# A change to a kernel

A Trainium2 kernel in Tile. Each change is traced through the code before it is run; then its result is given, and at the end why.

## The reference

~~~python
import math
import jax, jax.numpy as jnp
from jax import lax
import numpy as np
D_MODEL = 1024
BATCH = 1
SEQ = 1024
DEPTH = 1
CHUNK = 64
Q_BLOCK = 128
GLA_HEADS = 4
GLA_DK = 128
GLA_DV = 256
GLA_LOWRANK = 16
GLA_GATE_TEMP = 16.0
MLA_HEADS = 8
MLA_Q_LORA = 384
MLA_KV_LORA = 256
MLA_NOPE = 128
MLA_ROPE = 64
MLA_V = 128
ROPE_THETA = 10000.0
D_FF = ((8 * D_MODEL // 3 + 255) // 256) * 256
NORM_EPS = 1e-6
IN_SPLITS = (
    GLA_HEADS * GLA_DK,
    GLA_HEADS * GLA_DK,
    GLA_HEADS * GLA_DV,
    GLA_HEADS * GLA_DV,
    GLA_LOWRANK,
    MLA_Q_LORA,
    MLA_KV_LORA,
    MLA_ROPE,
)
D_IN = sum(IN_SPLITS)
GLA_WIDTH = GLA_HEADS * GLA_DV
MLA_WIDTH = MLA_HEADS * MLA_V
kernel_name = "hybrid_gla_mla_gated_sandwich_block"
def rms_norm(x, g):
    xf = x.astype(jnp.float32)
    y = xf * lax.rsqrt(jnp.mean(xf * xf, axis=-1, keepdims=True) + NORM_EPS)
    return (y * g.astype(jnp.float32)).astype(x.dtype)
def rope_tables(positions):
    inv_freq = 1.0 / (ROPE_THETA ** (jnp.arange(0, MLA_ROPE, 2, dtype=jnp.float32) / MLA_ROPE))
    ang = positions.astype(jnp.float32)[..., None] * inv_freq
    return jnp.cos(ang), jnp.sin(ang)
def apply_rope(x, cos, sin):
    half = x.shape[-1] // 2
    x1 = x[..., :half].astype(jnp.float32)
    x2 = x[..., half:].astype(jnp.float32)
    out = jnp.concatenate([x1 * cos - x2 * sin, x2 * cos + x1 * sin], axis=-1)
    return out.astype(x.dtype)
def gla_branch(h_q, h_k, h_v, h_g, h_a, w_a2, b_a2, gla_norm):
    B, S, _ = h_q.shape
    n_chunks = S // CHUNK
    f32 = jnp.float32
    q = h_q.reshape(B, S, GLA_HEADS, GLA_DK).astype(f32) * (GLA_DK ** -0.5)
    k = h_k.reshape(B, S, GLA_HEADS, GLA_DK).astype(f32)
    v = h_v.reshape(B, S, GLA_HEADS, GLA_DV).astype(f32)
    log_a = jax.nn.log_sigmoid((h_a @ w_a2 + b_a2).astype(f32)) / GLA_GATE_TEMP
    log_a = log_a.reshape(B, S, GLA_HEADS, GLA_DK)
    def to_chunks(t):
        return t.reshape(B, n_chunks, CHUNK, GLA_HEADS, t.shape[-1]).transpose(1, 0, 3, 2, 4)
    q, k, v, log_a = to_chunks(q), to_chunks(k), to_chunks(v), to_chunks(log_a)
    b = jnp.cumsum(log_a, axis=3)
    b_end = b[:, :, :, -1:, :]
    k_dec = k * jnp.exp(b_end - b)
    chunk_decay = jnp.exp(b_end[:, :, :, 0, :])
    def step(state, inp):
        qc, kc, vc, dc = inp
        state = dc[..., None] * state + jnp.einsum('bhck,bhcv->bhkv', kc, vc)
        out = jnp.einsum('bhck,bhkv->bhcv', qc, state)
        return state, out
    state0 = jnp.zeros((B, GLA_HEADS, GLA_DK, GLA_DV), f32)
    _, o = lax.scan(step, state0, (q, k_dec, v, chunk_decay))
    o = o.transpose(1, 0, 3, 2, 4).reshape(B, S, GLA_HEADS, GLA_DV)
    o = rms_norm(o, gla_norm)
    g = h_g.reshape(B, S, GLA_HEADS, GLA_DV).astype(f32)
    o = o * jax.nn.silu(g)
    return o.reshape(B, S, GLA_WIDTH).astype(h_q.dtype)
def mla_branch(c_q, c_kv, k_pe, cos, sin, q_norm, w_uq, kv_norm, w_ukv):
    B, S, _ = c_q.shape
    q = (rms_norm(c_q, q_norm) @ w_uq).reshape(B, S, MLA_HEADS, MLA_NOPE + MLA_ROPE)
    q_nope = q[..., :MLA_NOPE]
    q_pe = apply_rope(q[..., MLA_NOPE:], cos[:, :, None, :], sin[:, :, None, :])
    kv = (rms_norm(c_kv, kv_norm) @ w_ukv).reshape(B, S, MLA_HEADS, MLA_NOPE + MLA_V)
    k_nope = kv[..., :MLA_NOPE]
    v = kv[..., MLA_NOPE:]
    k_pe = apply_rope(k_pe, cos, sin)
    scale = (MLA_NOPE + MLA_ROPE) ** -0.5
    n_blocks = S // Q_BLOCK
    def blocks(t):
        return t.reshape(B, n_blocks, Q_BLOCK, MLA_HEADS, t.shape[-1]).transpose(1, 0, 2, 3, 4)
    key_chunk = jnp.arange(S) // CHUNK
    def attend(args):
        qn_b, qp_b, blk = args
        s = (jnp.einsum('bqhd,bkhd->bhqk', qn_b, k_nope)
             + jnp.einsum('bqhr,bkr->bhqk', qp_b, k_pe)).astype(jnp.float32) * scale
        q_chunk = (blk * Q_BLOCK + jnp.arange(Q_BLOCK)) // CHUNK
        mask = key_chunk[None, :] <= q_chunk[:, None]
        s = jnp.where(mask[None, None], s, -jnp.inf)
        p = jax.nn.softmax(s, axis=-1).astype(v.dtype)
        return jnp.einsum('bhqk,bkhd->bqhd', p, v)
    o = lax.map(attend, (blocks(q_nope), blocks(q_pe), jnp.arange(n_blocks)))
    return o.transpose(1, 0, 2, 3, 4).reshape(B, S, MLA_WIDTH)
def setup_inputs(seed: int = 0) -> dict:
    key = jax.random.key(seed)
    ks = jax.random.split(key, 24)
    f32 = jnp.float32
    def w(k, shape, fan_in):
        return jax.random.normal(k, shape, f32) * (fan_in ** -0.5)
    def gain(k, dim):
        return 1.0 + 0.02 * jax.random.normal(k, (DEPTH, dim), f32)
    x = jax.random.normal(ks[0], (BATCH, SEQ, D_MODEL), f32)
    offsets = jax.random.randint(ks[1], (BATCH, 1), 0, 4096, dtype=jnp.int32)
    positions = offsets + jnp.arange(SEQ, dtype=jnp.int32)[None, :]
    return {
        "x": x,
        "positions": positions,
        "pre_mix_norm": gain(ks[2], D_MODEL),
        "w_in": w(ks[3], (DEPTH, D_MODEL, D_IN), D_MODEL),
        "w_a2": w(ks[4], (DEPTH, GLA_LOWRANK, GLA_HEADS * GLA_DK), GLA_LOWRANK),
        "b_a2": 0.1 * jax.random.normal(ks[5], (DEPTH, GLA_HEADS * GLA_DK), f32),
        "gla_norm": gain(ks[6], GLA_DV),
        "w_o_gla": w(ks[7], (DEPTH, GLA_WIDTH, D_MODEL), GLA_WIDTH),
        "q_norm": gain(ks[8], MLA_Q_LORA),
        "w_uq": w(ks[9], (DEPTH, MLA_Q_LORA, MLA_HEADS * (MLA_NOPE + MLA_ROPE)), MLA_Q_LORA),
        "kv_norm": gain(ks[10], MLA_KV_LORA),
        "w_ukv": w(ks[11], (DEPTH, MLA_KV_LORA, MLA_HEADS * (MLA_NOPE + MLA_V)), MLA_KV_LORA),
        "w_o_mla": w(ks[12], (DEPTH, MLA_WIDTH, D_MODEL), MLA_WIDTH),
        "w_gate": w(ks[13], (DEPTH, D_MODEL, 2 * D_MODEL), D_MODEL),
        "b_gate": 0.02 * jax.random.normal(ks[14], (DEPTH, 2 * D_MODEL), f32),
        "w_out": w(ks[15], (DEPTH, D_MODEL, D_MODEL), D_MODEL),
        "post_mix_norm": gain(ks[16], D_MODEL),
        "pre_ffn_norm": gain(ks[17], D_MODEL),
        "w_ffn_gate": w(ks[18], (DEPTH, D_MODEL, D_FF), D_MODEL),
        "w_ffn_up": w(ks[19], (DEPTH, D_MODEL, D_FF), D_MODEL),
        "w_ffn_down": w(ks[20], (DEPTH, D_FF, D_MODEL), D_FF),
        "post_ffn_norm": gain(ks[21], D_MODEL),
    }
def reference(x, positions, pre_mix_norm, w_in, w_a2, b_a2, gla_norm, w_o_gla,
              q_norm, w_uq, kv_norm, w_ukv, w_o_mla, w_gate, b_gate, w_out,
              post_mix_norm, pre_ffn_norm, w_ffn_gate, w_ffn_up, w_ffn_down,
              post_ffn_norm):
    cos, sin = rope_tables(positions)
    split_points = list(np.cumsum(IN_SPLITS)[:-1])
    for l in range(DEPTH):
        h = rms_norm(x, pre_mix_norm[l])
        proj = h @ w_in[l]
        h_q, h_k, h_v, h_g, h_a, c_q, c_kv, k_pe = jnp.split(proj, split_points, axis=-1)
        y_a = gla_branch(h_q, h_k, h_v, h_g, h_a, w_a2[l], b_a2[l], gla_norm[l]) @ w_o_gla[l]
        y_b = mla_branch(c_q, c_kv, k_pe, cos, sin, q_norm[l], w_uq[l], kv_norm[l], w_ukv[l]) @ w_o_mla[l]
        gates = jax.nn.sigmoid(h @ w_gate[l] + b_gate[l])
        g_a, g_b = jnp.split(gates, 2, axis=-1)
        mixed = (g_a * y_a + g_b * y_b) @ w_out[l]
        x = x + rms_norm(mixed, post_mix_norm[l])
        h = rms_norm(x, pre_ffn_norm[l])
        f = (jax.nn.silu(h @ w_ffn_gate[l]) * (h @ w_ffn_up[l])) @ w_ffn_down[l]
        x = x + rms_norm(f, post_ffn_norm[l])
    return x
_drawn_inputs = setup_inputs
def setup_inputs(seed=0):
    import zlib
    import numpy as np
    out = dict(_drawn_inputs(seed))
    spreads = {}
    factors = {'gla_norm': 27.216,
     'q_norm': 8.0,
     'kv_norm': 8.0,
     'b_gate': 8.0,
     'post_mix_norm': 3.474,
     'pre_ffn_norm': 3.449,
     'post_ffn_norm': 16.398,
     'b_a2': 3.849}
    for name, (base, spread) in spreads.items():
        noise = np.random.default_rng([zlib.crc32(name.encode()), seed]).standard_normal(out[name].shape)
        drawn = base * np.exp(spread * noise) if base else spread * noise
        out[name] = __import__('jax').numpy.asarray(drawn.astype(out[name].dtype))
    for name, factor in factors.items():
        out[name] = (out[name] * factor).astype(out[name].dtype)
    return out
~~~

## The kernel

This version passes the check below. Parts that the changes do not touch are left out, as marked.

~~~python
import math
from contextlib import ExitStack
import concourse.bass as bass
import concourse.tile as tile
from concourse import mybir
F32 = mybir.dt.float32
F32R = mybir.dt.float32r
I32 = mybir.dt.int32
AF = mybir.ActivationFunctionType
ALU = mybir.AluOpType
AX = mybir.AxisListType
PSUM = bass.MemoryType.PSUM
DRAM = bass.MemoryType.DRAM
P = 128
D = 1024
KD = D // P
S = 1024
NT = S // P
H2 = 512
HEADS_A = 4
DV = 256
HEADS_B = 8
CQ = 3
CKV = 2
NOPE = 128
ROPE = 64
DFF = 2816
KF = DFF // P
KH = KF // 2
EPS = 1e-6
MASKED = -3.0e38
INV_FREQ_BITS = [
# ... lines 33 to 37 left out
G_PRE, G_PM, G_PF, G_PO, G_Q, G_KV, G_GLA, G_BG, G_INV, G_ONE = 0, 8, 16, 24, 32, 35, 37, 39, 55, 56
G_N = 57
C_ID, C_ONES, C_REV, C_CH = 0, 128, 256, 384
C_N = 414
NU = 34
NH = 13
NRAW = 7
NW = 7
NPRE = 16
HPRE = 14
def body(tc, a, out):
    nc = tc.nc
    act, dve, pe, pool, dma = nc.scalar, nc.vector, nc.tensor, nc.gpsimd, nc.sync.dma_start
    ctx = ExitStack()
    cp = ctx.enter_context(tc.tile_pool(name="cp", bufs=1))
    sp = ctx.enter_context(tc.tile_pool(name="sp", bufs=1))
    pp = ctx.enter_context(tc.tile_pool(name="pp", bufs=1, space=PSUM))
    dp = ctx.enter_context(tc.tile_pool(name="dp", bufs=1, space=DRAM))
    cnt = [0]
    def nm(s):
        cnt[0] += 1
        return f"{s}_{cnt[0]}"
    def U(shape, dt=F32, name="u"):
        return sp.tile(shape, dt, tag="u", name=nm(name), bufs=NU)
    def Hf(name="h", dt=F32, shape=(P, H2)):
        return sp.tile(list(shape), dt, tag="h", name=nm(name), bufs=NH)
    def A(shape=(P, 2, H2), name="pA"):
        return pp.tile(list(shape), F32, tag="A", name=nm(name), bufs=2)
    def B(shape=(P, H2), name="pB"):
        return pp.tile(list(shape), F32, tag="B", name=nm(name), bufs=4)
    def A1(name):
        return A(name=name)[:, 0]
    def tiny(n, name="ty"):
        return sp.tile([P, n], F32, tag="tiny", name=nm(name), bufs=16)
    def mm(o, l, r, start, stop, skip=False):
        pe.matmul(o, l, r, start=start, stop=stop, skip_group_check=skip)
    def mm3(o, l, r, first, last, skip=False):
        mm(o, l[0], r[0], first, False, skip)
        mm(o, l[0], r[1], False, False, skip)
        mm(o, l[1], r[0], False, last, skip)
    def split(src, h, l):
        act.copy(h, src)
        dve.tensor_tensor(l, src, h.bitcast(F32), op=ALU.subtract)
    def wraw(src):
        n = src.shape[-1]
        raw = sp.tile([P, H2], F32, tag="raw", name=nm("raw"), bufs=NRAW)[:, :n]
        dma(raw, src)
        return raw
    def wop(src):
        n = src.shape[-1]
        h = sp.tile([P, H2], F32R, tag="wh", name=nm("wh"), bufs=NW)[:, :n]
        l = sp.tile([P, H2], F32R, tag="wl", name=nm("wl"), bufs=NW)[:, :n]
        split(src, h, l)
        return h, l
    def wload(src, n=P):
        res = []
        w = src.shape[-1]
        for c in range(0, w, H2):
            e = min(w, c + H2)
            h, l = wop(wraw(src[:, c:e]))
            for k in range((e - c) // n):
                res.append((h[:, k * n:(k + 1) * n], l[:, k * n:(k + 1) * n]))
        return res
    def cols(t, sl):
        return t[0][:, sl], t[1][:, sl]
    def proj(o, w, acts, sl):
        for kt, t in enumerate(acts):
            mm3(o, w[kt], cols(t, sl), kt == 0, kt == len(acts) - 1)
    HS = [slice(0, 512), slice(512, 1024)]
    ALL = slice(0, H2)
    def run(gen, n=1):
        if gen is not None:
            for _ in range(n):
                if next(gen, None) is None:
                    return
    def finish(gen):
        for _ in gen:
            pass
    bg = []
    def back(n=1):
        while bg and n > 0:
            if next(bg[0], None) is None:
                bg.pop(0)
            else:
                n -= 1
    cst = cp.tile([P, C_N], F32, name="cst")
    gn = cp.tile([P, G_N], F32, name="gn")
    tc.keep_in_program_order(act.preload_act_table_set("trig_and_small"))
    ident = cst[:, C_ID:C_ID + P]
    ones = cst[:, C_ONES:C_ONES + P]
    mhalf = cp.tile([P, 1], F32, name="mhalf")
    pool.memset(mhalf, -0.5)
    def g(c):
        return gn[:, c:c + 1]
    def rpow(dst, src, n):
        pool.tensor_tensor(dst, src, mhalf.broadcast_to([P, n]), op=ALU.pow)
    def norm(sq, dim, box, want_tok=None, ps=B):
        pst = ps(name="p_nrm1")
        sqs = sq if isinstance(sq, list) else [sq]
        for j in range(4):
            for i, s in enumerate(sqs):
                mm(pst[:, 2 * j:2 * j + 2], s[:, j * P:(j + 1) * P], ones[:, 0:2], i == 0, i == len(sqs) - 1)
        v = tiny(4)
        dve.tensor_scalar(v, pst[:, 0:8:2], 1.0 / dim, EPS, op0=ALU.mult, op1=ALU.add)
        r = tiny(4) if want_tok is None else want_tok
        rpow(r, v, 4)
        yield 1
        yield 1
        pb = ps(name="p_nrm2")
        for j in range(4):
            mm(pb[:, j * P:(j + 1) * P], r[:, j:j + 1].broadcast_to([P, P]), ident, True, True)
        rb = Hf("rb")
        act.copy(rb, pb)
        box.append(rb)
    csD = dp.tile([2, 32, 1024], F32, name="csD")
    cnD = dp.tile([5, P, 1024], F32, name="cnD")
    kpD = dp.tile([2, P, 1024], F32, name="kpD")
    crD = dp.tile([5, 2, P, H2], F32, name="crD")
    krD = dp.tile([64, 1024], F32, name="krD")
    oD = dp.tile([8, P, 1024], F32, name="oD")
    ogD = dp.tile([8, P, 1024], F32, name="ogD")
    gaD = dp.tile([8, P, 1024], F32, name="gaD")
    maD = dp.tile([8, P, H2], F32, name="maD")
    mgD = dp.tile([2, 8, P, H2], F32, name="mgD")
    gbD = dp.tile([8, P, 1024], F32, name="gbD")
    omD = dp.tile([8, P, 1024], F32, name="omD")
    x1D = dp.tile([2, 8, P, H2], F32, name="x1D")
    p1D = dp.tile([2, 16, P, H2], F32, name="p1D")
    hnD = dp.tile([8, P, 1024], F32, name="hnD")
    fD = dp.tile([7, KH, P, H2], F32, name="fD")
    sD = dp.tile([4, 4, P, KH * P], F32, name="sD")
    def rotary():
        R = lambda: Hf("rr", F32, (P, 256))
        pos = Hf("pos", I32, (P, 256))
        dma(pos, a["pos"])
        MAGIC = 1.5 * 2 ** 23
        TWO_PI = 2 * math.pi
        PI1 = math.floor(TWO_PI * 2 ** 12) / 2 ** 12
        PI2 = math.floor((TWO_PI - PI1) * 2 ** 28) / 2 ** 28
        PI3 = TWO_PI - PI1 - PI2
        def rnd(src, scale):
            t, o = R(), R()
            dve.tensor_scalar(t, src, scale, MAGIC, op0=ALU.mult, op1=ALU.add)
            dve.tensor_scalar(o, t, MAGIC, None, op0=ALU.subtract)
            return o
        def fma(n, c, add):
            o = R()
            dve.scalar_tensor_tensor(o, n, c, add, op0=ALU.mult, op1=ALU.add)
            return o
        def turns(m, step):
            c = (step / TWO_PI) % 1.0
            c = c - round(c)
            ch = round(c * 2 ** 12) / 2 ** 12
            f = R()
            dve.tensor_scalar(f, m, ch, None, op0=ALU.mult)
            r = rnd(f, 1.0)
            o = R()
            dve.tensor_tensor(o, f, r, op=ALU.subtract)
            return fma(m, c - ch, o)
        def wrap(v):
            n = rnd(v, 1.0 / TWO_PI)
            v = fma(n, -PI1, v)
            v = fma(n, -PI2, v)
            return fma(n, -PI3, v)
# ... lines 202 to 235 left out
    sq = U([P, 1024], name="sq")
# ... lines 237 to 246 left out
        for i, sl in enumerate(pieces):
# ... lines 248 to 265 left out
    rtok = cp.tile([P, NT], F32, name="rtok")
# ... lines 267 to 281 left out
        elif kt in (1, 3):
# ... lines 283 to 312 left out
    rev = cp.tile([P, P + 30], F32R, name="rev")
    act.copy(rev, cst[:, C_REV:C_REV + P + 30])
    dec = cp.tile([P, HEADS_A, 2 * NT], F32, name="dec")
# ... lines 316 to 353 left out
    def op4(srcs, name):
        res = []
        for s in srcs:
            hl = U([P, 2, H2], F32R, name)
            split(s, hl[:, 0], hl[:, 1])
            res.append((hl[:, 0], hl[:, 1]))
        return res
    def bprod(o, w, bop, first=True):
        h, l = w
        for k in range(4):
            ksl = slice(k * P, (k + 1) * P)
            mm3(o, (h[:, ksl], l[:, ksl]), bop[k], first and k == 0, k == 3, not first)
    def wino(ops, slot, groups, npre):
        kept = {}
        def prep(gi):
            wn, m0, m1, use = groups[gi]
            r = [[wraw(a[wn][m][:, i * H2:(i + 1) * H2]) for i in range(2)] for m in (m0, m1)]
# ... lines 371 to 384 left out
        def flush(depth):
            while len(pend) > depth:
                w, f = pend.pop(0)
                f(w)
        def task0(src, f):
            pend.append((wop(src), f))
            flush(2)
        def early1(gi):
            wn, m0, m1, use = groups[gi]
            r = [wraw(a[wn][m0][:, i * H2:(i + 1) * H2]) for i in range(2)]
# ... lines 395 to 397 left out
            def f1(w):
                st["x"] = B(name="p_pre")
                bprod(st["x"], w, ops["b11"])
                p1 = Hf("p1")
                act.copy(p1, st["x"])
                dma(p1D[slot, gi], p1)
            def f2(w):
                bprod(st["x"], w, ops["b21"], False)
                use(0, st["x"])
            task0(r[0], f1)
# ... lines 408 to 410 left out
        def full(gi, d, nxt, side):
            use = groups[gi][3]
            st = {}
            def banks():
                if gi % 2:
                    st["y"], st["z"], st["w"], st["x"] = [B(name="p_wb") for _ in range(4)]
                else:
                    q1, q2 = A(name="p_wa"), A(name="p_wa")
                    st["y"], st["z"], st["w"], st["x"] = q1[:, 0], q1[:, 1], q2[:, 0], q2[:, 1]
            def f1(w):
                banks()
                bprod(st["x"], w, ops["b11"])
                st["p1"] = Hf("p1")
                act.copy(st["p1"], st["x"])
            def f6(w):
                if gi < npre:
                    banks()
                    st["p1"] = kept.pop(gi)
                st["u2"], st["u3"] = Hf("u2"), Hf("u3")
                bprod(st["y"], w, ops["t2"])
                dve.tensor_tensor(st["u2"], st["y"], st["p1"], op=ALU.add)
            def f2(w):
                bprod(st["x"], w, ops["b21"], False)
                use(0, st["x"])
            def f7(w):
                bprod(st["y"], w, ops["t3"], False)
                dve.tensor_tensor(st["u3"], st["y"], st["p1"], op=ALU.add)
                if gi < npre:
                    c22()
            def f5(w):
                bprod(st["z"], w, ops["t1"])
                if gi >= npre:
                    c22()
            def c22():
                c = Hf("c22")
                dve.tensor_tensor(c, st["z"], st["u3"], op=ALU.add)
                use(3, c)
            def f4(w):
                bprod(st["w"], w, ops["t4"])
                dve.tensor_tensor(st["u3"], st["w"], st["u3"], op=ALU.add)
                use(2, st["u3"])
            def f3(w):
                bprod(st["z"], w, ops["b22"], False)
                dve.tensor_tensor(st["u2"], st["z"], st["u2"], op=ALU.add)
                use(1, st["u2"])
            res = None
            def task(src, f):
                task0(src, f)
                if gi % 2 == 0:
                    side(gi)
            if gi >= npre:
                task(d["a11"], f1)
            task(d["s2"], f6)
            if gi >= npre:
                task(d["a12"], f2)
            for n, f in ((("s3", f7), ("s1", f5)) if gi >= npre else (("s1", f5), ("s3", f7))):
                task(d[n], f)
            if nxt is not None:
                res = prep(nxt)
            task(d["a22"], f4)
            task(d["s4"], f3)
            return res
        def early():
            for gi in range(npre):
                yield from early1(gi)
            flush(0)
        def rest(side=lambda gi: None):
            d = prep(0)
            for gi in range(len(groups)):
                d = full(gi, d, gi + 1 if gi + 1 < len(groups) else None, side)
            flush(0)
        return early(), rest, lambda: flush(0)
    def t_ops(ops, b11, b12, b21, b22):
        t3 = Hf("t3")
        dve.tensor_tensor(t3, b22, b12, op=ALU.subtract)
        if len(ops["b22"]) < 4:
            ops["b22"] += op4([b22], "b22")
        yield 1
        dve.tensor_tensor(b12, b12, b11, op=ALU.subtract)
        dve.tensor_tensor(b22, b22, b12, op=ALU.subtract)
        ops["t2"] += op4([b22], "t2")
        ops["t3"] += op4([t3], "t3")
        ops["t1"] += op4([b12], "t1")
        dve.tensor_tensor(b21, b21, b22, op=ALU.subtract)
        ops["t4"] += op4([b21], "t4")
        yield 1
    def spilled_ops(ops, src):
        for p in range(4):
            blk = []
            for q, j in ((p, 0), (p, 1), (p + 4, 0), (p + 4, 1)):
                t = Hf("hb")
                dma(t, src[q][:, HS[j]])
                blk.append(t)
            yield 1
            yield from t_ops(ops, *blk)
    def load4(src):
        t = Hf("ld")
        dma(t, src)
        return op4([t], "ld")[0]
    def down_sums():
        for p in range(4):
            for c in range(0, KH * P, H2):
                e = min(KH * P, c + H2)
                a11, a12, a21, a22 = [wraw(a["wfd"][2 * p + i][:, k * KH * P + c:k * KH * P + e]) for i in range(2) for k in range(2)]
                yield 1
                dve.tensor_tensor(a22, a21, a22, op=ALU.add)
                dve.tensor_tensor(a21, a11, a21, op=ALU.subtract)
                dve.tensor_tensor(a11, a22, a11, op=ALU.subtract)
                dve.tensor_tensor(a12, a12, a11, op=ALU.subtract)
                for i, t in enumerate((a22, a11, a21, a12)):
                    dma(sD[i, p][:, c:e], t)
                yield 1
    def latent_norm(i):
        m0, n, gcol = ((0, CQ, G_Q), (CQ, CKV, G_KV))[i]
        for j in range(2):
            ts = []
            for m in range(m0, m0 + n):
                t = Hf("cl")
                dma(t, crD[m, j])
                ts.append(t)
            yield 1
            for k, t in enumerate(ts):
                act.activation(t, t, AF.Square)
                if k:
                    dve.tensor_tensor(ts[0], ts[0], t, op=ALU.add)
            yield 1
            box = []
            yield from norm(ts[0], n * P, box)
            ts = []
            for m in range(m0, m0 + n):
                t = Hf("cl")
                dma(t, crD[m, j])
                ts.append(t)
            yield 1
            for k, t in enumerate(ts):
                dve.scalar_tensor_tensor(t, t, g(gcol + k), box[0], op0=ALU.mult, op1=ALU.mult)
                dma(cnD[m0 + k][:, HS[j]], t)
            yield 1
# ... lines 549 to 560 left out
    def rot_tables():
        c = U([P, 1024], name="cos")
        s = U([P, 1024], name="sin")
        for q in range(4):
            dma(c[32 * q:32 * q + 32], csD[0])
            dma(s[32 * q:32 * q + 32], csD[1])
        act.mul(s[0:64], s[0:64], -1.0)
        return c, s
# ... lines 569 to 601 left out
    QS = P ** -0.5
    def gla_scan(hd, vh):
# ... lines 604 to 606 left out
        def kvp(t):
# ... lines 608 to 621 left out
            return sh, sl
        def out(t, sh, sl):
            if t % 2 == 0:
                o[t // 2] = B((P, 2, DV), "p_o")
# ... lines 626 to 665 left out
    def v_proj(hd, vh):
        wv = wload(a["wv"][hd], DV)
        for t4 in range(2):
            ps = A((P, 4, DV), "p_v")
            for tt in range(4):
                for kt in range(KD):
                    mm3(ps[:, tt], cols(hn[kt][t4], slice(tt * P, (tt + 1) * P)), wv[kt], kt == 0, kt == KD - 1)
                if tt == 3:
                    vh.append((U([P, 4, DV], F32R, "vh"), U([P, 4, DV], F32R, "vl")))
                    split(ps, *vh[t4])
                yield 1
    def q_evict(ps):
        pv = ps.rearrange("p a (t e c) -> p (a t) e c", t=4, e=2)
        for e in range(2):
            csl = slice(64 * e, 64 * e + 64)
            act.activation(qm[e][0][:, :, csl], pv[:, :, e], AF.Copy, scale=QS)
            dve.scalar_tensor_tensor(qm[e][1][:, :, csl], pv[:, :, e], QS, qm[e][0][:, :, csl].bitcast(F32), op0=ALU.mult, op1=ALU.subtract)
    hops = dict(b11=[t[0] for t in hn[:4]], b21=[t[0] for t in hn[4:]], b22=[t[1] for t in hn[4:]],
                t1=[], t2=[], t3=[], t4=[])
    def lat_use(m0, m1):
        def use(i, src):
            t = Hf("cr")
            act.copy(t, src)
            dma(crD[(m0, m1)[i // 2], i % 2], t)
        return use
    def gate_use(m0, m1):
        def use(i, src):
            m = (m0, m1)[i // 2]
            t = Hf("gate")
            act.activation(t, src, AF.Sigmoid, bias=g(G_BG + m))
            dma((gaD[m] if m < 8 else gbD[m - 8])[:, HS[i % 2]], t)
        return use
    def og_use(m0, m1):
        o = {}
        def load(i):
            o[i] = Hf("o")
            dma(o[i], oD[(m0, m1)[i // 2]][:, HS[i % 2]])
        def use(i, src):
            t = Hf("sg")
            act.activation(t, src, AF.Silu)
            t2 = o.pop(i)
            dve.tensor_tensor(t, t, t2, op=ALU.mult)
            dma(ogD[(m0, m1)[i // 2]][:, HS[i % 2]], t)
# ... lines 709 to 716 left out
    for _ in v_proj(0, vs[0]):
        run(dgen)
    for _ in range(4):
        run(hpre)
        run(dgen)
    finish(dgen)
    hflush()
    ggen = spilled_ops(hops, hnD)
    sums = down_sums()
    for hd in range(HEADS_A):
        if hd:
            w = wload(a["wq"][hd])
            ps = A(name="p_q")
            for j in range(2):
                proj(ps[:, j], w, [t[j] for t in hn], ALL)
                finish(sgen)
                back()
            q_evict(ps)
        for e in range(2):
            rsl = slice(64 * e, 64 * e + 64)
            for t2 in range(4):
                tsl = slice(2 * t2, 2 * t2 + 2)
                split(kF[t2][rsl, :, hd * P:(hd + 1) * P], kdm[e][0][rsl, tsl], kdm[e][1][rsl, tsl])
        fill = v_proj(hd + 1, vs[hd + 1]) if hd + 1 < HEADS_A else hpre
        sgen = gla_scan(hd, vs[hd])
        for i in range(NT + 2):
            run(sgen)
            run(fill)
            if 2 <= i < 2 + 6:
                run(sums)
            if hd == HEADS_A - 1 and i >= 5:
                run(ggen)
        if hd + 1 < HEADS_A:
            finish(fill)
            back(2)
    back(100)
    for _ in hpre:
        finish(sgen)
        run(ggen)
    finish(ggen)
    lgen = [x for i in range(2) for x in [latent_norm(i)]]
    def side(gi):
        if gi >= 2:
            while lgen and next(lgen[0], None) is None:
                lgen.pop(0)
    hrest(side)
    for x in lgen:
        finish(x)
    def gla_out(j, ogs, use):
        for m in range(8):
            w = wload(a["wog"][m])
            ga = Hf("ga")
# ... lines 769 to 778 left out
    for i in range(5):
# ... lines 780 to 782 left out
        split(t, h, l)
        cn.append((h, l))
    kp = []
    for i in range(2):
        t = U([P, 1024], F32R, "kp")
        dma(t.bitcast(F32), kpD[i])
        kp.append(t)
    ct, st = rot_tables()
    SC = (NOPE + ROPE) ** -0.5
    qs, vv, qn, kn = {}, {}, {}, {}
    def pair_prep(pr):
        w = wload(a["wqp"][pr])
        q2 = [U([P, 1024], F32R, "qs") for _ in range(2)]
        for j in range(2):
# ... lines 797 to 803 left out
            ql = Hf("ql", F32R)
            act.copy(q2[0][:, HS[j]], r)
            dve.tensor_copy(q2[1][:, HS[j]], r)
            dve.tensor_tensor(ql, r, q2[0][:, HS[j]].bitcast(F32), op=ALU.subtract)
            for b in (0, 64):
                dma(q2[0][b + 32:b + 64, HS[j]].bitcast(F32), ql[b:b + 32].bitcast(F32))
                dma(q2[1][b:b + 32, HS[j]].bitcast(F32), ql[b + 32:b + 64].bitcast(F32))
            yield 1
        for hh in range(2):
            qs[2 * pr + hh] = q2[hh]
        yield from head_prep(2 * pr)
        w = wload(a["wv2"][pr], DV)
        v = [(U([P, 4, DV], F32R, "v2h"), U([P, 4, DV], F32R, "v2l")) for _ in range(2)]
# ... lines 817 to 826 left out
    def head_prep(hd):
        for name, d, c in (("wqn", qn, cn[:CQ]), ("wkn", kn, cn[CQ:])):
            w = wload(a[name][hd])
            t = (U([P, 1024], F32R, "qnh"), U([P, 1024], F32R, "qnl"))
            d[hd] = t
            for j in range(2):
                ps = B(name="p_" + name)
                proj(ps, w, c, HS[j])
                split(ps, t[0][:, HS[j]], t[1][:, HS[j]])
                yield 1
# ... lines 837 to 865 left out
        res = []
# ... lines 867 to 879 left out
    def av(hd, blk, ptt):
        po = B((P, 256), "p_av")
        for j in range(2 * blk + 2):
            th, tl = ptt[j // 2]
            vsl = slice((hd % 2) * P, (hd % 2) * P + P)
            v2 = vv[hd // 2][j // 4]
            mm3(po, (v2[0][:, j % 4, vsl], v2[1][:, j % 4, vsl]), (th[:, j % 2], tl[:, j % 2]), j == 0, j == 2 * blk + 1)
        bsl = slice(blk * 256, blk * 256 + 256)
        omf = Hf("omf", F32, (P, 256))
        act.copy(omf, po)
        dma(omD[hd][:, bsl], omf)
    finish(pair_prep(0))
    def prep_all():
        yield from head_prep(1)
        for pr in range(1, HEADS_B // 2):
            yield from pair_prep(pr)
            yield from head_prep(2 * pr + 1)
# ... lines 897 to 903 left out
    gen = prep_all()
# ... lines 905 to 927 left out
    def merge_ops():
        ptt = pt(pend[1], pend[2])
        yield 1
        av(pend[0], pend[1], ptt)
        yield 1
        yield from spilled_ops(mops, omD)
    mgen = merge_ops()
    def half0_ops():
        for n, k0 in (("b11", 0), ("b21", 4)):
            for kt in range(k0, k0 + 4):
                mops[n].append(load4(omD[kt][:, HS[0]]))
                if kt % 2:
                    yield 1
    h0gen = half0_ops()
    for i, _ in enumerate(gout):
# ... lines 943 to 947 left out
        def use(i, src):
            m, j = (m0, m1)[i // 2], i % 2
            gb = Hf("gb")
            dma(gb, gbD[m][:, HS[j]])
            if j == 0:
                ma = Hf("ma")
                dma(ma, maD[m])
            dve.tensor_tensor(gb, src, gb, op=ALU.mult)
            if j == 0:
                dve.tensor_tensor(gb, gb, ma, op=ALU.add)
            dma(mgD[j, m], gb)
        return use
    early, rest, _ = wino(mops, 0, [("wom", m, m + 1, merge_use(m, m + 1)) for m in range(0, 8, 2)], 4)
    for _ in early:
        run(mgen)
    finish(mgen)
    rest()
    def half_out(j, wname, acts, sl, nk, filler=None, mid=None):
        raw = [U([P, 2, H2], name="raw") for _ in range(4)]
        sq = Hf("sq")
# ... lines 968 to 987 left out
    def load_x(j):
        t = [U([P, 2, H2], name="xr") for _ in range(4)]
        for m in range(8):
            dma(t[m // 2][:, m % 2], a["xT"][m][:, HS[j]])
        return [t[m // 2][:, m % 2] for m in range(8)]
    def pre_ffn(j, raw, sq, xr):
        yield 1
        yield 1
        box = []
# ... lines 997 to 999 left out
        for m in range(8):
# ... lines 1001 to 1003 left out
            if m == 0:
                act.activation(sq2, raw[m], AF.Square)
            else:
                t = Hf()
                act.activation(t, raw[m], AF.Square)
                dve.tensor_tensor(sq2, sq2, t, op=ALU.add)
            yield 1
        yield 1
        box = []
        yield from norm([sq2], D, box)
        rb = box[0]
        for m in range(8):
            dve.scalar_tensor_tensor(raw[m], raw[m], g(G_PF + m), rb, op0=ALU.mult, op1=ALU.mult)
            if m % 2:
                yield 1
    x0 = load_x(0)
    mp = [load4(mgD[0, m]) for m in range(8)]
    ogs = []
    r0, s0 = half_out(0, "wout", mp, ALL, KD, lambda m: ogs.append(load4(ogD[m][:, HS[1]])))
    b11, b21 = [], []
    def chain0():
        yield from pre_ffn(0, r0, s0, x0)
        for k in range(4):
            b11.extend(op4([r0[k]], "b11"))
        yield 1
        for k in range(4):
            b21.extend(op4([r0[4 + k]], "b21"))
        yield 1
    c0 = chain0()
    mp = []
    def merge1(m, ga):
        t = Hf("mg")
        dma(t, mgD[1, m])
        dve.tensor_tensor(ga, ga, t, op=ALU.add)
        mp.extend(op4([ga], "mp"))
    for i, _ in enumerate(gla_out(1, ogs, merge1)):
        if i % 2:
            run(c0)
    r1, s1 = half_out(1, "wout", mp, ALL, KD, None, c0)
    finish(c0)
    x1 = load_x(1)
    fops = dict(b11=b11, b21=b21, b22=[], t1=[], t2=[], t3=[], t4=[])
    def ffn_ops():
        yield from pre_ffn(1, r1, s1, x1)
        for p in range(4):
            yield from t_ops(fops, r0[p], r1[p], r0[p + 4], r1[p + 4])
    fgen = ffn_ops()
    sg = {}
    def gate_of(mp_):
        def use(i, src):
            t = Hf("sg")
            act.activation(t, src, AF.Silu)
            sg[mp_, i] = t
        return use
    def up_of(mp_, pre):
        f = {}
        def load(i):
            if i == 1 and pre:
                f[0] = Hf("f11")
                dma(f[0], fD[0, mp_])
        def use(i, src):
            t = sg.pop((mp_, i))
            dve.tensor_tensor(t, src, t, op=ALU.mult)
            if i != 1:
                dma(fD[(0, 0, 1, 6)[i], mp_], t)
            if i or not pre:
                f[i] = t
            if i == 1:
                b11, b12, b21, b22 = [f.pop(k) for k in range(4)]
                ta, tb = U([P, 2, H2], name="ta"), U([P, 2, H2], name="tb")
                dve.tensor_tensor(ta[:, 0], b22, b12, op=ALU.subtract)
                dve.tensor_tensor(ta[:, 1], b12, b11, op=ALU.subtract)
                dve.tensor_tensor(tb[:, 0], b22, ta[:, 1], op=ALU.subtract)
                dve.tensor_tensor(tb[:, 1], b21, tb[:, 0], op=ALU.subtract)
                for k, o in ((3, ta[:, 0]), (5, ta[:, 1]), (2, tb[:, 0]), (4, tb[:, 1])):
                    dma(fD[k, mp_], o)
        use.load = load
        return use
    fgroups = []
    for mp_ in range(KH):
        fgroups.append(("wfg", mp_, mp_ + KH, gate_of(mp_)))
        fgroups.append(("wfu", mp_, mp_ + KH, up_of(mp_, 2 * mp_ + 1 < NPRE)))
    early, rest, _ = wino(fops, 1, fgroups, NPRE)
    for _ in early:
        run(fgen)
    finish(fgen)
    rest()
    H4 = H2 // 2
    QS4 = [slice(0, H4), slice(H4, H2)]
    def last_norm(j, raw, sq):
        box = []
        yield 1
        yield from norm(sq, D, box, ps=A1)
        rb = box[0]
        for m in range(8):
            xr = Hf("xr")
            dma(xr, x1D[j, m])
            dve.scalar_tensor_tensor(raw[m], raw[m], g(G_PO + m), rb, op0=ALU.mult, op1=ALU.mult)
            dve.tensor_tensor(raw[m], raw[m], xr, op=ALU.add)
            dma(out[m][:, HS[j]], raw[m])
            yield 1
    def load_set(n, res):
        for k in range(KH):
            res.append(load4(fD[n, k]))
            yield 1
    def weights(n, p):
        if n in (0, 1):
            return a["wfd"][2 * p][:, n * KH * P:(n + 1) * KH * P]
        if n == 4:
            return a["wfd"][2 * p + 1][:, KH * P:]
        return sD[{2: 1, 3: 2, 5: 0, 6: 3}[n], p]
    def prod(n, p, o, first, gens, sl=ALL):
        src = weights(n, p)
        for k0 in range(0, KH, 4):
            k1 = min(KH, k0 + 4)
            w = wload(src[:, k0 * P:k1 * P])
            for k in range(k0, k1):
                mm3(o[:, sl], w[k - k0], cols(ops[k], sl), first and k == 0, k == KH - 1, not first)
            for x in gens:
                run(x)
    def halves():
        t = [U([P, 2, H2], name="raw") for _ in range(2)]
        return [t[p // 2][:, p % 2] for p in range(4)]
    def square(box, src, sl=ALL):
        if not box:
            box.append(Hf("sq"))
            act.activation(box[0][:, sl], src, AF.Square)
        else:
            t = Hf("t")
            act.activation(t[:, sl], src, AF.Square)
            dve.tensor_tensor(box[0][:, sl], box[0][:, sl], t[:, sl], op=ALU.add)
    nxt = []
    finish(load_set(0, nxt))
    raw0, raw1, sq0, sq1 = [None] * 8, [None] * 8, [], []
    ln0 = None
    for n in range(7):
        ops, nxt = nxt, []
        loader = load_set(n + 1, nxt) if n < 6 else iter(())
        if n in (0, 4):
            bank = [A(name="p_wfd") for _ in range(2)]
            bank = [bank[p // 2][:, p % 2] for p in range(4)]
        elif n in (2, 5):
            bank = [B(name="p_wfd") for _ in range(4)]
        if n in (0, 1, 2, 3, 4):
            dst = halves()
        if n == 0:
            p1 = dst
        elif n == 2:
            u2 = dst
        elif n == 3:
            u3 = dst
        for p in range(4 if n < 6 else 2):
            prod(n, p, bank[p], n in (0, 2, 4, 5), (loader, ln0))
            if n == 0:
                act.copy(p1[p], bank[p])
            elif n == 1:
                square(sq0, bank[p])
                act.copy(dst[p], bank[p])
                raw0[2 * p] = dst[p]
            elif n in (2, 3):
                dve.tensor_tensor(dst[p], bank[p], p1[p], op=ALU.add)
            elif n == 4:
                dve.tensor_tensor(dst[p], bank[p], u3[p], op=ALU.add)
                raw0[2 * p + 1] = dst[p]
                square(sq0, dst[p])
            elif n == 5:
                dve.tensor_tensor(u3[p], bank[p], u3[p], op=ALU.add)
                raw1[2 * p + 1] = u3[p]
                square(sq1, u3[p])
            else:
                dve.tensor_tensor(u2[p], bank[p], u2[p], op=ALU.add)
                raw1[2 * p] = u2[p]
                square(sq1, u2[p])
        finish(loader)
        if n == 4:
            ln0 = last_norm(0, raw0, sq0)
    finish(ln0)
    sq1 = sq1[0]
    def finish4(q, sl, t):
        xr = [Hf("xr") for _ in range(4)]
        xr = [xr[m // 2][:, (m % 2) * H4:(m % 2) * H4 + H4] for m in range(8)]
        for m in range(8):
            dma(xr[m], x1D[1, m][:, sl])
        yield 1
        pst = A1("p_nrm1")
        for j in range(2):
            jsl = slice(sl.start + j * P, sl.start + j * P + P)
            mm(pst[:, 2 * j:2 * j + 2], sq1[:, jsl], ones[:, 0:2], True, False)
            mm(pst[:, 2 * j:2 * j + 2], t[:, jsl], ones[:, 0:2], False, True)
        v, r = tiny(2), tiny(2)
        dve.tensor_scalar(v, pst[:, 0:4:2], 1.0 / D, EPS, op0=ALU.mult, op1=ALU.add)
        rpow(r, v, 2)
        yield 1
        yield 1
        pb = A1("p_nrm2")[:, :H4]
        for j in range(2):
            mm(pb[:, j * P:(j + 1) * P], r[:, j:j + 1].broadcast_to([P, P]), ident, True, True)
        for m in range(8):
            d = raw1[m][:, sl]
            dve.scalar_tensor_tensor(d, d, g(G_PO + m), pb, op0=ALU.mult, op1=ALU.mult)
            (pool if m % 3 == 0 else dve).tensor_tensor(d, d, xr[m], op=ALU.add)
            dma(out[m][:, H2 + sl.start:H2 + sl.stop], d)
            if m % 2:
                yield 1
    def last(p, q, gen):
        sl = QS4[q]
        prod(6, p, bank[p], False, (gen,), sl)
        dve.tensor_tensor(u2[p][:, sl], bank[p][:, sl], u2[p][:, sl], op=ALU.add)
        raw1[2 * p] = u2[p]
        t = Hf("t")
        act.activation(t[:, sl], u2[p][:, sl], AF.Square)
        if p < 3:
            dve.tensor_tensor(sq1[:, sl], sq1[:, sl], t[:, sl], op=ALU.add)
        return t
    gen = None
    for q in range(2):
        last(2, q, gen)
        t = last(3, q, gen)
        if gen is not None:
            finish(gen)
        gen = finish4(q, QS4[q], t)
    finish(gen)
    ctx.close()
def _blocks(w, cols=128):
    import numpy as np
    k, m = w.shape
    return np.ascontiguousarray(w.reshape(k // 128, 128, m // cols, cols).transpose(2, 1, 0, 3).reshape(m // cols, 128, (k // 128) * cols))
def layout(inputs):
    import numpy as np
    f = {k: np.asarray(v) for k, v in inputs.items()}
    o = {}
# ... lines 1235 to 1264 left out
    o["wfu"] = _blocks(f["w_ffn_up"][0])
    o["wfd"] = _blocks(f["w_ffn_down"][0])
    gn = np.zeros((128, G_N), np.float32)
    for c, n in ((G_PRE, "pre_mix_norm"), (G_PM, "post_mix_norm"), (G_PF, "pre_ffn_norm"), (G_PO, "post_ffn_norm"),
# ... lines 1269 to 1271 left out
    gn[:, G_INV] = np.tile(np.array(INV_FREQ_BITS, np.uint32).view(np.float32), 4)
# ... lines 1273 to 1282 left out
def kernel(**inputs):
    import numpy as np
    import concourse.bacc as bacc
    from concourse.bass_utils import run_bass_kernel_spmd
    nc = bacc.Bacc("TRN2", target_bir_lowering=False, num_devices=1)
    arrays, aps = {}, {}
    for name, t in layout(inputs).items():
        arrays[f"in_{name}_dram"] = t
        aps[name] = nc.dram_tensor(f"in_{name}_dram", t.shape, mybir.dt.from_np(t.dtype), kind="ExternalInput").ap()
    out = nc.dram_tensor("out_0_dram", (8, 128, 1024), F32, kind="ExternalOutput").ap()
# ... lines 1293 to 1298 left out
~~~

## The check

Each version is built for the chip and then run in the instruction-level simulator with its race detector on. The run must end, and the outputs must be finite and agree with the reference within bounds. A version can fail by a data race, a semaphore race, a deadlock, NaN or inf, wrong values, a read of memory that it has not written, or a refusal by the build. The simulator fills memory that was never written with NaN and refuses most reads of bytes that still belong to an earlier tile. Tile gives a tile its slot at its first write; tiles of one tag take their slots in the order in which the code first writes them, while other ready work may be reordered; a deadlock over slots is found when the kernel is built.

## Change 1, to the kernel above

~~~diff
--- before.py
+++ after.py
@@ -65,8 +65,6 @@
         return pp.tile(list(shape), F32, tag="A", name=nm(name), bufs=2)
     def B(shape=(P, H2), name="pB"):
         return pp.tile(list(shape), F32, tag="B", name=nm(name), bufs=4)
-    def A1(name):
-        return A(name=name)[:, 0]
     def tiny(n, name="ty"):
         return sp.tile([P, n], F32, tag="tiny", name=nm(name), bufs=16)
     def mm(o, l, r, start, stop, skip=False):
@@ -131,8 +129,8 @@
         return gn[:, c:c + 1]
     def rpow(dst, src, n):
         pool.tensor_tensor(dst, src, mhalf.broadcast_to([P, n]), op=ALU.pow)
-    def norm(sq, dim, box, want_tok=None, ps=B):
-        pst = ps(name="p_nrm1")
+    def norm(sq, dim, box, want_tok=None):
+        pst = B(name="p_nrm1")
         sqs = sq if isinstance(sq, list) else [sq]
         for j in range(4):
             for i, s in enumerate(sqs):
@@ -143,7 +141,7 @@
         rpow(r, v, 4)
         yield 1
         yield 1
-        pb = ps(name="p_nrm2")
+        pb = B(name="p_nrm2")
         for j in range(4):
             mm(pb[:, j * P:(j + 1) * P], r[:, j:j + 1].broadcast_to([P, P]), ident, True, True)
         rb = Hf("rb")
@@ -164,7 +162,7 @@
     x1D = dp.tile([2, 8, P, H2], F32, name="x1D")
     p1D = dp.tile([2, 16, P, H2], F32, name="p1D")
     hnD = dp.tile([8, P, 1024], F32, name="hnD")
-    fD = dp.tile([7, KH, P, H2], F32, name="fD")
+    fD = dp.tile([8, KH, P, H2], F32, name="fD")
     sD = dp.tile([4, 4, P, KH * P], F32, name="sD")
     def rotary():
         R = lambda: Hf("rr", F32, (P, 256))
@@ -456,8 +454,7 @@
             res = None
             def task(src, f):
                 task0(src, f)
-                if gi % 2 == 0:
-                    side(gi)
+                side(gi)
             if gi >= npre:
                 task(d["a11"], f1)
             task(d["s2"], f6)
@@ -756,7 +753,7 @@
     finish(ggen)
     lgen = [x for i in range(2) for x in [latent_norm(i)]]
     def side(gi):
-        if gi >= 2:
+        if gi >= 2 and gi % 2 == 0:
             while lgen and next(lgen[0], None) is None:
                 lgen.pop(0)
     hrest(side)
@@ -1059,23 +1056,23 @@
         f = {}
         def load(i):
             if i == 1 and pre:
-                f[0] = Hf("f11")
-                dma(f[0], fD[0, mp_])
+                f[0] = Hf("f12")
+                dma(f[0], fD[7, mp_])
         def use(i, src):
             t = sg.pop((mp_, i))
             dve.tensor_tensor(t, src, t, op=ALU.mult)
-            if i != 1:
-                dma(fD[(0, 0, 1, 6)[i], mp_], t)
+            if i or pre:
+                dma(fD[(7, 0, 5, 6)[i], mp_], t)
             if i or not pre:
                 f[i] = t
             if i == 1:
-                b11, b12, b21, b22 = [f.pop(k) for k in range(4)]
+                b12, b11, b22, b21 = [f.pop(k) for k in range(4)]
                 ta, tb = U([P, 2, H2], name="ta"), U([P, 2, H2], name="tb")
-                dve.tensor_tensor(ta[:, 0], b22, b12, op=ALU.subtract)
                 dve.tensor_tensor(ta[:, 1], b12, b11, op=ALU.subtract)
                 dve.tensor_tensor(tb[:, 0], b22, ta[:, 1], op=ALU.subtract)
+                dve.tensor_tensor(ta[:, 0], b22, b12, op=ALU.subtract)
                 dve.tensor_tensor(tb[:, 1], b21, tb[:, 0], op=ALU.subtract)
-                for k, o in ((3, ta[:, 0]), (5, ta[:, 1]), (2, tb[:, 0]), (4, tb[:, 1])):
+                for k, o in ((1, tb[:, 0]), (2, ta[:, 0]), (3, tb[:, 1]), (4, ta[:, 1])):
                     dma(fD[k, mp_], o)
         use.load = load
         return use
@@ -1083,17 +1080,29 @@
     for mp_ in range(KH):
         fgroups.append(("wfg", mp_, mp_ + KH, gate_of(mp_)))
         fgroups.append(("wfu", mp_, mp_ + KH, up_of(mp_, 2 * mp_ + 1 < NPRE)))
+    def load_set(n, res):
+        for k in range(KH):
+            res.append(load4(fD[n, k]))
+            yield 1
     early, rest, _ = wino(fops, 1, fgroups, NPRE)
     for _ in early:
         run(fgen)
     finish(fgen)
-    rest()
+    nxt = []
+    loader = load_set(0, nxt)
+    cnt_side = [0]
+    def side(gi):
+        if gi == KF - 1:
+            cnt_side[0] += 1
+            if cnt_side[0] > 3:
+                run(loader, 2)
+    rest(side)
     H4 = H2 // 2
     QS4 = [slice(0, H4), slice(H4, H2)]
     def last_norm(j, raw, sq):
         box = []
         yield 1
-        yield from norm(sq, D, box, ps=A1)
+        yield from norm(sq, D, box)
         rb = box[0]
         for m in range(8):
             xr = Hf("xr")
@@ -1102,16 +1111,13 @@
             dve.tensor_tensor(raw[m], raw[m], xr, op=ALU.add)
             dma(out[m][:, HS[j]], raw[m])
             yield 1
-    def load_set(n, res):
-        for k in range(KH):
-            res.append(load4(fD[n, k]))
-            yield 1
     def weights(n, p):
-        if n in (0, 1):
-            return a["wfd"][2 * p][:, n * KH * P:(n + 1) * KH * P]
-        if n == 4:
+        if n in (0, 6):
+            k = n // 6
+            return a["wfd"][2 * p][:, k * KH * P:(k + 1) * KH * P]
+        if n == 3:
             return a["wfd"][2 * p + 1][:, KH * P:]
-        return sD[{2: 1, 3: 2, 5: 0, 6: 3}[n], p]
+        return sD[{1: 1, 2: 2, 4: 0, 5: 3}[n], p]
     def prod(n, p, o, first, gens, sl=ALL):
         src = weights(n, p)
         for k0 in range(0, KH, 4):
@@ -1132,52 +1138,53 @@
             t = Hf("t")
             act.activation(t[:, sl], src, AF.Square)
             dve.tensor_tensor(box[0][:, sl], box[0][:, sl], t[:, sl], op=ALU.add)
-    nxt = []
-    finish(load_set(0, nxt))
     raw0, raw1, sq0, sq1 = [None] * 8, [None] * 8, [], []
     ln0 = None
+    finish(loader)
     for n in range(7):
         ops, nxt = nxt, []
-        loader = load_set(n + 1, nxt) if n < 6 else iter(())
-        if n in (0, 4):
-            bank = [A(name="p_wfd") for _ in range(2)]
-            bank = [bank[p // 2][:, p % 2] for p in range(4)]
-        elif n in (2, 5):
-            bank = [B(name="p_wfd") for _ in range(4)]
-        if n in (0, 1, 2, 3, 4):
+        loader = load_set((1, 2, 3, 4, 6, 5)[n], nxt) if n < 6 else iter(())
+        if n == 0:
+            xb = [A(name="p_wfd") for _ in range(2)]
+            xb = [xb[p // 2][:, p % 2] for p in range(4)]
+        elif n in (1, 3, 4):
+            yb = [B(name="p_wfd") for _ in range(4)]
+        bank = xb if n in (0, 6) else yb
+        if n in (0, 1, 2, 3, 6):
             dst = halves()
         if n == 0:
             p1 = dst
+        elif n == 1:
+            u2 = dst
         elif n == 2:
-            u2 = dst
-        elif n == 3:
             u3 = dst
+        elif n == 6:
+            c11 = dst
         for p in range(4 if n < 6 else 2):
-            prod(n, p, bank[p], n in (0, 2, 4, 5), (loader, ln0))
+            prod(n, p, bank[p], n in (0, 1, 3, 4), (loader, ln0))
             if n == 0:
                 act.copy(p1[p], bank[p])
-            elif n == 1:
-                square(sq0, bank[p])
-                act.copy(dst[p], bank[p])
-                raw0[2 * p] = dst[p]
-            elif n in (2, 3):
+            elif n in (1, 2):
                 dve.tensor_tensor(dst[p], bank[p], p1[p], op=ALU.add)
+            elif n == 3:
+                dve.tensor_tensor(dst[p], bank[p], u3[p], op=ALU.add)
+                raw1[2 * p + 1] = dst[p]
+                square(sq1, dst[p])
             elif n == 4:
-                dve.tensor_tensor(dst[p], bank[p], u3[p], op=ALU.add)
-                raw0[2 * p + 1] = dst[p]
-                square(sq0, dst[p])
+                dve.tensor_tensor(u3[p], bank[p], u3[p], op=ALU.add)
+                raw0[2 * p + 1] = u3[p]
+                square(sq0, u3[p])
             elif n == 5:
-                dve.tensor_tensor(u3[p], bank[p], u3[p], op=ALU.add)
-                raw1[2 * p + 1] = u3[p]
-                square(sq1, u3[p])
+                dve.tensor_tensor(u2[p], bank[p], u2[p], op=ALU.add)
+                raw0[2 * p] = u2[p]
+                square(sq0, u2[p])
             else:
-                dve.tensor_tensor(u2[p], bank[p], u2[p], op=ALU.add)
-                raw1[2 * p] = u2[p]
-                square(sq1, u2[p])
+                square(sq1, bank[p])
+                act.copy(c11[p], bank[p])
+                raw1[2 * p] = c11[p]
         finish(loader)
-        if n == 4:
+        if n == 5:
             ln0 = last_norm(0, raw0, sq0)
-    finish(ln0)
     sq1 = sq1[0]
     def finish4(q, sl, t):
         xr = [Hf("xr") for _ in range(4)]
@@ -1185,7 +1192,7 @@
         for m in range(8):
             dma(xr[m], x1D[1, m][:, sl])
         yield 1
-        pst = A1("p_nrm1")
+        pst = B(name="p_nrm1")
         for j in range(2):
             jsl = slice(sl.start + j * P, sl.start + j * P + P)
             mm(pst[:, 2 * j:2 * j + 2], sq1[:, jsl], ones[:, 0:2], True, False)
@@ -1195,7 +1202,7 @@
         rpow(r, v, 2)
         yield 1
         yield 1
-        pb = A1("p_nrm2")[:, :H4]
+        pb = B(name="p_nrm2")[:, :H4]
         for j in range(2):
             mm(pb[:, j * P:(j + 1) * P], r[:, j:j + 1].broadcast_to([P, P]), ident, True, True)
         for m in range(8):
@@ -1205,23 +1212,24 @@
             dma(out[m][:, H2 + sl.start:H2 + sl.stop], d)
             if m % 2:
                 yield 1
-    def last(p, q, gen):
+    def last(p, q, gens):
         sl = QS4[q]
-        prod(6, p, bank[p], False, (gen,), sl)
-        dve.tensor_tensor(u2[p][:, sl], bank[p][:, sl], u2[p][:, sl], op=ALU.add)
-        raw1[2 * p] = u2[p]
+        prod(6, p, xb[p], False, gens, sl)
         t = Hf("t")
-        act.activation(t[:, sl], u2[p][:, sl], AF.Square)
+        act.activation(t[:, sl], xb[p][:, sl], AF.Square)
+        act.copy(c11[p][:, sl], xb[p][:, sl])
+        raw1[2 * p] = c11[p]
         if p < 3:
             dve.tensor_tensor(sq1[:, sl], sq1[:, sl], t[:, sl], op=ALU.add)
         return t
     gen = None
     for q in range(2):
-        last(2, q, gen)
-        t = last(3, q, gen)
+        last(2, q, (ln0, gen))
+        t = last(3, q, (ln0, gen))
         if gen is not None:
             finish(gen)
         gen = finish4(q, QS4[q], t)
+        finish(ln0)
     finish(gen)
     ctx.close()
 def _blocks(w, cols=128):
~~~

### Trace

1. Hunks in order.
- `A1` is removed. `norm` loses `ps`, so both of its PSUM tiles take tag B.
- `fD` grows from 7 to 8 sets (DRAM).
- `task` calls `side(gi)` for every gi, and the latent `side` now tests evenness itself.
- `up_of`: the reload uses `fD[7]`, the store map becomes `(7, 0, 5, 6)`, the unpacking becomes `b12, b11, b22, b21`, and the sums go to sets 1 to 4.
- `load_set` moves ahead of `rest`, and a new `side` runs the set-0 loader during the last group.
- `last_norm` drops `ps=A1`, and `weights` is renumbered.
- Final loop: loader order `(1, 2, 3, 4, 6, 5)`, `xb` on tag A and `yb` on tag B, new branches.
- `finish4` uses B, `last` accumulates into `xb`, and `finish(ln0)` moves into the q loop.

2. Norm on B. Does any caller still pass `ps` or `A1`? The printed callers are `norm(ts[0], n * P, box)`, `norm([sq2], D, box)` and `norm(sq, D, box)`, and `finish4` now names B. None is left over in the printed lines; callers inside omitted lines are not visible.

3. `side` per task. Before, `side` ran only for even gi. `hrest(side)` now gets every gi and filters with `gi >= 2 and gi % 2 == 0`, so behaviour is equal. `rest()` for `mops` keeps the default lambda.

4. The new `side` in the FFN. There are 2 × 11 = 22 groups and KF - 1 = 21, so it fires in the last group. gi = 21 ≥ npre = 16 gives seven tasks: a11, s2, a12, s3, s1, a22, s4. Calls 4 to 7 run the loader twice each, so k = 0..7 is loaded. Set 0 rows 0..7 come from `use(1)` of mp_ 0..7, i.e. gi up to 15, all completed earlier in code. The remaining k = 8, 9, 10 follow in `finish(loader)` after `rest`, whose `flush(0)` ran `use(1)` of mp_ = 10. Every row of set 0 is written before it is read, and Tile tracks the DRAM dependency.

5. U slots (34) there. The seven operand lists hold 28. At call 4, `flush(2)` leaves a12 and s3 pending, so f1 and f6 have run: b11 and t2 (8 slots) have had their last reader. 20 remain, plus sa and sb of gi = 21 (2), plus ta/tb of the previous group (2), plus 2 loads. At call 5 f2 has run and b21 goes. The sum stays below 34.
Hf (13): four `sg`, p1, u2, u3, c22 and a passing `ld` also fit. No slot cycle appears.

6. PSUM. gi = 21 is odd and uses four B tiles, so tag A (2 tiles) serves `xb`. `yb` takes four B tiles at n = 1, again at n = 3 and at n = 4. Each old tile's last reader (n = 2, then n = 3) is earlier in code. During n = 6 `ln0` and `finish4` take B tiles, while `yb`'s last reads were at n = 5.
Is `xb` safe from n = 0 to n = 6? It opens with start at n = 0, and each p has its own 2 KiB bank (`[:, p % 2]` of 2 × 512 fp32). No other matmul writes those tiles, so the written bits stay set. n = 6 with start False adds onto P1, as the PSUM page of the Trainium skill describes for accumulation where the bit is set. `act.copy(p1[p], bank[p])` only reads. A synchronised read amid a group is allowed by that page.

7. U in the final loop. n = 2: p1, u2, u3 (6) plus two operand sets (22) = 28. n = 3: u2, u3, dst plus 22 = 28. n = 6: u2, u3, the n = 3 dst and c11 (8) plus 11. It fits. Hf holds sq0 and sq1 and short-lived tiles.

8. Meaning of the sets. `wino` gives `use(0)` = row 0 half 0, `use(1)` = row 0 half 1, `use(2)` = row 1 half 0, `use(3)` = row 1 half 1: `(m0,m1)[i // 2]`, `i % 2`. After `b12, b11, b22, b21 = [f.pop(k) for k in range(4)]` the halves are exchanged: b11' = i1, b12' = i0, b21' = i3, b22' = i2.
Stores by `(7, 0, 5, 6)[i]`: i0 → 7 (only if pre, which the reload needs), i1 → 0, i2 → 5, i3 → 6. So set 0 = b11', set 5 = b22', set 6 = b21'.
Sums: t1 = b12' - b11' → 4, t2 = b22' - t1 → 1, t3 = b22' - b12' → 2, t4 = b21' - t2 → 3.

9. Weights by n. `down_sums` stores s1, s2, s3, s4 as `sD[0..3]`. New `weights`: n = 0 a11, 1 s2, 2 s3, 3 a22, 4 s1, 5 `sD[3]` = s4, 6 a12 (k = 1).
Required partners: a11·b11', s2·t2, s3·t3, a22·t4, s1·t1, s4·b22', a12·b21'. That is sets 0, 1, 2, 3, 4, 5, 6 for n = 0..6.

10. Which set is actually loaded? `loader = load_set((1, 2, 3, 4, 6, 5)[n], nxt)` fills the next n. First trip n = 0 loads set 1 for n = 1: t2 with s2, right. Middle trip n = 2 loads set 3 for n = 3: t4 with a22, right. n = 3 loads set 4 for n = 4: t1 with s1, right. n = 4 loads set 6 for n = 5: b21' meets s4. n = 5 loads set 5 for n = 6: b22' meets a12.
Could the store map compensate? It would have to put i2 in 6 and i3 in 5; the printed tuple `(7, 0, 5, 6)` puts i2 in 5 and i3 in 6. The unpacking agrees that f[2] is b22' and f[3] is b21'.

11. Effect checked against true products. raw1[2p] is token half 1: it needs a11·i1 + a12·i3. It gets a11·i1 + a12·i2, mixing tokens of half 0 into half 1. raw0[2p] needs u2 + s1·t1 + s4·b22' and gets s4·b21'. The odd blocks (n = 3: u3 + a22·t4; n = 4: u3 + s1·t1) are right. Even blocks of both halves are wrong, sq0 and sq1 with them, so the normalised odd blocks shift as well. i2 and i3 are independent activations of different tokens, so the error is of the size of the values themselves, and `post_ffn_norm` scales it by about 16.

12. The tail, briefly. `last` reads `xb` twice on ACT after its matmuls. `c11` is written by column halves, and `finish4` for q = 0 touches columns 0..255 only. A second `finish(ln0)` on an exhausted generator does nothing. All sets read were written, so neither NaN nor an unwritten read arises.

13. Weighing: the slot, PSUM and DRAM orders examined close. The exchanged last two loads give finite, wrong values on every schedule. Omitted lines of `wino` and others are unseen but cannot re-pair these sets. The forecast is wrong values.

Verdict before the run: it gives wrong values (chance of passing: 4 in 100).

### Result

The version gave wrong values.

~~~text
output 0 (1, 1024, 1024): relative error 8.588e-01 (under 2e-2 is asked for); farthest at (0, 111, 550): 46.418983459472656 for -57.38258361816406
~~~

## Trying a fix

Step 10 of the trace found this fault, and step 11 its effect. The relative error 8.588e-01, with 46.418983459472656 for -57.38258361816406 at (0, 111, 550), fits the even blocks both losing their true last product. The setting line is `load_set((1, 2, 3, 4, 6, 5)[n], nxt)`; it must load set n + 1.

~~~diff
--- before.py
+++ after.py
@@ -1144,5 +1144,5 @@
     for n in range(7):
         ops, nxt = nxt, []
-        loader = load_set((1, 2, 3, 4, 6, 5)[n], nxt) if n < 6 else iter(())
+        loader = load_set(n + 1, nxt) if n < 6 else iter(())
         if n == 0:
             xb = [A(name="p_wfd") for _ in range(2)]
~~~

Trip n = 5 now multiplies `sD[3]` by set 5, the half i2, and trip n = 6 multiplies the second half of `wfd` by set 6, the half i3. Both even blocks then match the products that `wino` forms. Each load keeps its count, tag and position, and both sets are stored before the loop, so slots and PSUM use do not change. The remaining risk is a fault that the wrong values hid. Chance of passing: 94 in 100.

The patched version passed the check.

The pass confirms that the right operand sets now reach the last two trips, within the check's bounds; the patched version was not run on a chip. The patch cures the fault: `sD[3]` meets b22 and a12 meets b21 again. It gives up only the exchanged load order, while the exchanged halves, the early loader and the tags of `xb` and `yb` stay. No run tested those parts alone. The printed code shows no second place to mend.

## Why change 1 failed

The deciding rule is the code's own algebra: `f3` in `wino` multiplies s4 by b22, and `f2` multiplies a12 by b21, so the final loop must form the same pairs. Before the change, `load_set(n + 1, nxt)` fetched each trip's set by its own number, and the numbers in `weights` followed it. A chip would compute the same wrong products.

The trace in hindsight. The forecast was right. Steps 8 to 10 decided it by running the loader order against the store map and the weights, and those steps hold. One detail of step 5 is false: the group before gi = 21 is gi = 20, a `wfg` group that makes no `ta` or `tb`; the pair counted there belongs to gi = 19, and the sum is unchanged. The recounts agree: 22 groups, 28 operand tiles less 8 at the fourth call, 8 rows loaded early and 3 after, 28 U tiles at n = 2 and n = 3. Step 2 left callers in omitted lines open; the patched version keeps the new `norm`, so that doubt closes for the check. Its pass likewise supports steps 6 and 7 on the retained `xb` and `yb` reuse, in the simulator.

To carry over. When a change renumbers the stored operand sets of a block product, write out for every trip the weight, the set that was loaded for it and what that set holds, and compare each pair with the algebra.
